# A change to a kernel

A Trainium2 kernel in raw Bass. Each change is traced through the code before it is run; then its result is given, and at the end why.

## The inputs

From the reference program:

~~~python
D_MODEL = 1024
BATCH = 1
SEQ = 256
DEPTH = 4
DEC_BATCH = 8
DEC_SEQ = 4
PAST_LEN = 1024
PAGE_SIZE = 128
N_MIXERS = 3
N_SSD = (DEPTH + 2) // 3
N_SWA = (DEPTH + 1) // 3
N_DIFF = DEPTH // 3
D_FF = -((-8 * D_MODEL) // (3 * 256)) * 256
SSM_EXPAND = 2
D_INNER = SSM_EXPAND * D_MODEL
SSM_HEAD_DIM = 64
SSM_HEADS = D_INNER // SSM_HEAD_DIM
SSM_GROUPS = 4
D_STATE = 128
CONV_W = 4
CONV_DIM = D_INNER + 2 * SSM_GROUPS * D_STATE
SSM_IN_DIM = 2 * D_INNER + 2 * SSM_GROUPS * D_STATE + SSM_HEADS
SSD_CHUNK = 128
HEAD_DIM = 64
N_ATTN_HEADS = 12
NUM_BUCKETS = 32
MAX_DISTANCE = 2048
SWA_GROUPS = ((128, 1), (512, 4), (2048, 16))
SWA_HEADS_PER_GROUP = N_ATTN_HEADS // len(SWA_GROUPS)
DIFF_KV_HEADS = 4
DIFF_REP = N_ATTN_HEADS // DIFF_KV_HEADS
DIFF_V_DIM = 2 * HEAD_DIM
DIFF_QKV_DIM = N_ATTN_HEADS * 2 * HEAD_DIM + DIFF_KV_HEADS * 2 * HEAD_DIM + DIFF_KV_HEADS * DIFF_V_DIM
Q_BLOCK = 128
EPS = 1e-6
kernel_name = 'hybrid_ssd_dilated_diff_decoder_step'
~~~

The reference program's inputs, by name, type and shape:

~~~text
x_prompt: float32 [1, 256, 1024]
x_sample: float32 [8, 4, 1024]
state_ssm_conv: float32 [2, 8, 3, 3072]
state_ssm: float32 [2, 8, 32, 64, 128]
cache_swa_kv0: float32 [1, 8, 128, 2, 4, 64]
cache_swa_kv1: float32 [1, 8, 512, 2, 4, 64]
cache_swa_kv2: float32 [1, 8, 1024, 2, 4, 64]
cache_diff_k: float32 [1, 80, 128, 4, 2, 64]
cache_diff_v: float32 [1, 80, 128, 4, 128]
page_table: int32 [8, 8]
rel_bias: float32 [32, 12]
norm_mix: float32 [4, 1024]
norm_ffn: float32 [4, 1024]
ffn_w_in: float32 [4, 1024, 5632]
ffn_w_out: float32 [4, 2816, 1024]
ssm_w_in: float32 [2, 1024, 5152]
ssm_conv_w: float32 [2, 4, 3072]
ssm_conv_b: float32 [2, 3072]
ssm_dt_bias: float32 [2, 32]
ssm_a_log: float32 [2, 32]
ssm_d: float32 [2, 32]
ssm_norm: float32 [2, 2048]
ssm_w_out: float32 [2, 2048, 1024]
swa_w_qkv: float32 [1, 1024, 2304]
swa_q_norm: float32 [1, 64]
swa_k_norm: float32 [1, 64]
swa_w_out: float32 [1, 768, 1024]
diff_w_qkv: float32 [1, 1024, 2560]
diff_q_norm: float32 [1, 64]
diff_k_norm: float32 [1, 64]
diff_lambda: float32 [1, 4, 64]
diff_out_norm: float32 [1, 128]
diff_w_out: float32 [1, 1536, 1024]
~~~

## The kernel

This version passes the check below. Parts that the changes do not touch are left out, as marked.

~~~python
import math
from contextlib import ExitStack, contextmanager
import numpy as np
import concourse.bass as bass
from concourse import mybir
F32 = mybir.dt.float32
F32R = mybir.dt.float32r
I32 = mybir.dt.int32
ALU = mybir.AluOpType
ACT = mybir.ActivationFunctionType
AX = mybir.AxisListType
ds = bass.ds
P = 128
D_MODEL = 1024
DEPTH = 4
SEQ = 256
NB, T = 8, 4
NS = NB * T
TOK = SEQ + NS
KD = D_MODEL // P
D_FF = 2816
KF = D_FF // P
# ... lines 23 to 27 left out
D_INNER = 2048
CI = D_INNER // P
GROUPS = 4
# ... lines 31 to 36 stand in the diff
EXT = SEQ + CONV_W - 1 + NB * (T + CONV_W - 1)
EXTS = SEQ + CONV_W - 1
NH = 12
# ... lines 40 to 44 left out
QD_C = 12
LAM_INIT = 0.8 - 0.6 * math.exp(-0.3 * 2)
SWA_ORDER = (3, 4, 5, 0, 1, 2, 6, 7, 8)
DIFF_ORDER = (6, 7, 0, 1, 2, 3, 4, 5, 8, 9)
C_ID, C_ONE, C_BLK, C_ANTI, C_TRI, C_TRIS, C_SAME, C_BCOL, C_COMB, C_LATE, C_END = (
    0, 128, 256, 384, 512, 640, 768, 896, 904, 956, 1000)
V_MIX, V_FFN, V_SSM, V_DOUT, V_QK, V_CONV = 0, 32, 64, 96, 97, 128
SB_END = 229344
XH_AT, XL_AT = SB_END - 8 * TOK * KD, SB_END - 4 * TOK * KD
W_AT = XH_AT - 16 * SLOT
G_AT = W_AT - 4 * TOK * 16
# ... lines 56 to 59 left out
        self.sem, self.step, self.base, self.seen = nc.alloc_semaphore(name), step, 0, 0
        Signal.every.append(self)
    def inc(self):
        self.seen += self.step * Signal.times
        return self.step
    def at(self, n):
        return n * self.step + self.base
@contextmanager
def repeat(eng, n):
    before = Signal.times
# ... lines 70 to 74 left out
    def __init__(self, n, kk, jj, loads, first_width=None):
        self.n, self.kk, self.jj, self.loads = n, kk, jj, loads
        self.width = kk * jj * P
        self.first_width = first_width or self.width
def columns(w, kk, jj, col0=0):
# ... lines 80 to 92 left out
def down_halves(w):
    wv, kk = w.rearrange("(k p) n -> p k n", p=P), KF // 2
# ... lines 95 to 100 left out
def build_program(nc, A, O):
# ... lines 102 to 128 left out
    ps = stack.enter_context(nc.psum_tensor("ps", [P, 8, 512], F32))
    ident, ones, blk64 = (cst[:, c:c + P] for c in (C_ID, C_ONE, C_BLK))
# ... lines 131 to 136 left out
    idr, id2, after = sb0("idr", [P, P], F32R), sb0("id2", [P, HEADS], F32R), sb0("after", [P, TOK], F32R)
    stream = dict(block=0, out=0, prep=0, norm=0)
# ... lines 139 to 141 left out
    x_done, xh_ready, xl_ready = S("x_done"), S("x_hi_ready"), S("x_lo_ready")
    sq_done, acc_done, sum_done, ln_done, rs_done = (
        S(n) for n in ("x_squared", "squares_added", "squares_summed", "mean_logged", "rstd_ready"))
    def load_block(sp, lin, i, g, wait=True):
# ... lines 146 to 148 left out
        for dst, src in lin.loads(i, raw[:, slot, :]):
            sp.dma_start(dst, src).then_inc(raw_loaded[slot].sem, 16)
    def split_hi(act, g, width):
        if g in split["hi"]:
            return
        split["hi"].add(g)
        s = g % 2
        act.wait_ge(raw_loaded[s].sem, (g // 2 + 1) * 32)
        if g >= 2:
            act.wait_ge(blocks_done.sem, g - 1)
        act.activation(wts["hi"][:, s, 0:width], raw[:, s, 0:width], ACT.Copy).then_inc(hi_ready.sem, 1)
    def split_lo(dve, g, width):
        if g in split["lo"]:
            return
        split["lo"].add(g)
        s = g % 2
        dve.wait_ge(hi_ready.sem, g + 1)
        if g >= 2:
# ... lines 167 to 189 stand in the diff
                for j, out in enumerate(outs):
                    for x_ in (seg.hi, seg.lo):
                        pe.matmul(out, W[0][:, kk, j, :], x_[:, k, :], stop=False,
# ... lines 193 to 199 stand in the diff
                    mm = pe.matmul(out, W[1][:, kk, j, :], seg.hi[:, k, :], start=False,
                                   stop=(part == parts - 1 and end), skip_group_check=True)
# ... lines 202 to 209 stand in the diff
        def __init__(self, lin, hi, lo, ready, ready_at, read, halves=1, places=None, banks=None):
            self.lin, self.hi, self.lo, self.ready, self.ready_at, self.halves = lin, hi, lo, ready, ready_at, halves
            if lin.jj == 2 and stream["out"] % 2:
                stream["out"] += 1
            self.b0, o0 = stream["block"], stream["out"]
# ... lines 215 to 228 left out
    oh16 = nc.alloc_sbuf_tensor_at("oh16", [P, 16, TOK], F32R, offset=XH_AT)
    G = nc.alloc_sbuf_tensor_at("G", [P, 16, TOK], F32, offset=G_AT)
    ol16 = nc.alloc_sbuf_tensor_at("ol16", [P, 16, TOK], F32R, offset=G_AT)
    split = {"hi": set(), "lo": set()}
    def prepare(n, gain, th=None, tl=None):
        th, tl = th or xh, tl or xl
        def act_part(act, c):
            act.wait_ge(x_done.sem, 8 * n + c + 1)
            act.activation(th[:, c, :], x[:, c, :], ACT.Identity, scale=vec[:, 0, gain + c:gain + c + 1]).then_inc(
                xh_ready.sem, 1)
        def dve_part(dve, c):
            dve.wait_ge(x_done.sem, 8 * n + c + 1)
# ... lines 241 to 244 left out
        def pool_part(pool, c):
            pool.wait_ge(x_done.sem, 8 * n + c + 1)
# ... lines 247 to 254 left out
    def rstd(n):
# ... lines 256 to 258 left out
        def act_part(act):
# ... lines 260 to 265 left out
            act.activation(rx[:, 1, :], rx[:, 0, :], ACT.Exp, scale=-0.5).then_inc(rs_done.sem, 1)
# ... lines 267 to 270 left out
    def roots_table(act):
        if tables["now"] != "roots":
            act.preload_act_table_set("natural_log_exp_and_others")
        tables["now"] = "roots"
    def gates_table():
        tables["now"] = "gates"
    def gates_ahead(act):
        if tables["now"] != "gates":
            act.preload_act_table_set("silu_and_others")
        tables["now"] = "gates"
    def rs_cols(a, b, n=1):
# ... lines 282 to 293 stand in the diff
        stream["norm"] += 1
        with phase() as (block, sb):
            xh2, xl2 = sb("xh2", [P, KD, TOK], F32R), sb("xl2", [P, KD, TOK], F32R)
            hh, hl = sb("hh", [P, KF, TOK], F32R), sb("hl", [P, KF, TOK], F32R)
# ... lines 298 to 306 stand in the diff
                       lambda k: hid_lo.at(k + 1), lambda c: (x_done, 8 * n_next + c + 1), halves=2)
            segs = (out, up, down)
            total = sum(s.lin.n for s in segs)
            prep_act, prep_dve, prep_pool = prepare(n_out, V_FFN + layer * KD, xh2, xl2)
            if next_gain is not None:
# ... lines 312 to 317 stand in the diff
                    if s.b0 <= at < s.b0 + s.lin.n:
                        return s.lin.width
                return nxt.first_width if nxt and at == out.b0 + total else 0
            @block.sync
            def _(sp):
                for seg in segs:
                    for i in range(2 if seg is out else 0, seg.lin.n):
                        load_block(sp, seg.lin, i, seg.b0 + i)
                for i in range(2 if nxt else 0):
# ... lines 327 to 336 stand in the diff
                    split_hi(act, out.b0 + i + 2, width_ahead(out, i))
                rs_act(act)
                for i in range(KF):
                    split_hi(act, up.b0 + i + 2, width_ahead(up, i))
# ... lines 341 to 345 left out
                    act.activation(hh[:, i, :], gh[:, r, :], ACT.Copy).then_inc(hid_hi.sem, hid_hi.inc())
                for i in range(2 * KD):
                    if i % 2 and next_gain is not None:
                        next_act(act, i // 2)
                    if width_ahead(down, i):
# ... lines 351 to 360 stand in the diff
                        c, o = i * jj + j, out.bank(i, j)
                        dve.tensor_tensor(x[:, c, :], x[:, c, :], ps[:, o, 0:TOK], ALU.add).then_inc(x_done.sem, 1)
                    for j in range(jj):
                        prep_dve(dve, i * jj + j)
                    split_lo(dve, out.b0 + i + 2, width_ahead(out, i))
# ... lines 366 to 380 left out
                for i in range(2 * KD):
                    c = i // 2
                    if i % 2:
                        down.done(dve, i)
                        dve.tensor_tensor(x[:, c, :], x[:, c, :], ps[:, down.bank(i), 0:TOK], ALU.add).then_inc(
                            x_done.sem, 1)
# ... lines 387 to 391 left out
            def _(pool):
# ... lines 393 to 402 left out
                for c in range(KD if next_gain is not None else 0):
                    next_pool(pool, c)
# ... lines 405 to 411 stand in the diff
                    block_mm(pe, up, i)
                for i in range(2 * KD):
                    block_mm(pe, down, i)
    def gain_after(layer):
        return V_MIX + (layer + 1) * KD if layer + 1 < DEPTH else None
# ... lines 417 to 422 left out
        for cache, dst, row, to, n in kept_rows(which):
# ... lines 424 to 432 left out
    dist_tab = nc.dram_tensor("dist_tab", (4, NH, 512), F32, kind="Internal").ap()
    loaded = S("loaded", 16)
    turned, moved, made = S("turned"), S("moved"), S("made")
    made2, tab_made, tab_moved, tab_stored = S("buffers_filled"), S("tables_made"), S("tables_moved"), S("stored", 16)
    def setup(nxt):
# ... lines 438 to 441 left out
        with phase() as (block, sb):
# ... lines 443 to 469 left out
            def _(sp):
# ... lines 471 to 481 left out
            def _(pool):
# ... lines 483 to 485 left out
            def _(pe):
# ... lines 487 to 514 left out
            def _(act):
# ... lines 516 to 531 left out
            def _(dve):
# ... lines 533 to 569 left out
    def finish():
        stored = S("stored", 16)
        with phase() as (block, sb):
# ... lines 573 to 575 left out
            def _(pe):
# ... lines 577 to 583 left out
            def _(dve):
# ... lines 585 to 590 left out
            def _(sp):
# ... lines 592 to 601 left out
    def ssd_first(layer):
        w = A["ssm_w_in"][layer // 3]
        first, rest = columns(w, KD, 1, col0=SSM_IN - P), columns(w, KD, 2, col0=D_INNER)
        return Linear(2, KD, 2, lambda i, slot: first(0, slot) if i == 0 else rest(i - 1, slot), KD * P)
    def ssd(layer, nxt):
        i_ssd = layer // 3
        w = A["ssm_w_in"][i_ssd]
        out_first = Linear(KD, CI, 1, columns(A["ssm_w_out"][i_ssd], CI, 1))
# ... lines 610 to 612 left out
        PAIRS, EARLY = CI // 2, 4
        with phase() as (block, sb):
            stT, tail = sb("stT", [P, CX, NB, 3]), sb("tail", [P, CX, 1 + NB, 3])
# ... lines 616 to 620 left out
            dtk, adk, arg, dec = (G[:, 8 + n, 96:96 + k * HEADS].rearrange("p (k h) -> p k h", h=HEADS)
# ... lines 622 to 624 left out
            acHL, cb = sb("acHL", [P, TOK], F32R), sb("cb", [P, GROUPS, TOK])
# ... lines 626 to 673 left out
            bc_seg = Seg(Linear(EARLY, KD, 2, columns(w, KD, 2, col0=2 * D_INNER)), xh, xl, xl_ready, x_ready,
                         lambda o: (xb_scaled, xb_scaled.at(2 * (1 + o // 2) + 2)),
                         places=[b0 + 2 + i for i in range(EARLY)], banks=lambda i, j: 2 * (i % 2) + j)
            g0 = b0 + 2 + EARLY
# ... lines 678 to 681 left out
            z_seg = Seg(Linear(PAIRS, KD, 2, columns(w, KD, 2)), xh, xl, xl_ready, x_ready,
                        lambda o: (z_scaled, z_scaled.at(o // 2 + 1)),
                        places=[g0 + 2 * i + 1 for i in range(PAIRS - 1)] + [g0 + CI - 2],
# ... lines 685 to 691 stand in the diff
                    return (dt_seg, x_seg)[m], 0
                if m < 2 + EARLY:
                    return bc_seg, m - 2
                k = m - 2 - EARLY
                if k == CI - 2:
                    return z_seg, PAIRS - 1
                return (z_seg, k // 2) if k % 2 else (x_seg, k // 2 + 1)
# ... lines 699 to 717 left out
            def _(sp):
# ... lines 719 to 732 left out
                for m in range(2, 4):
                    seg, i = block_of(m)
# ... lines 735 to 738 left out
                for m in range(4, 9):
                    seg, i = block_of(m)
                    load_block(sp, seg.lin, i, b0 + m)
                for k in range(CI + 2):
                    m = k + 9
                    if b0 + m <= last:
                        seg, i = block_of(m)
# ... lines 746 to 765 left out
                for r in range(2):
                    sp.wait_ge(f_out[r].sem, f_out[r].at(PAIRS // 2))
                sp.wait_ge(stored.sem, stored.at(6))
            @block.tensor
            def _(pe):
# ... lines 771 to 792 left out
                for t, n in TILES:
                    until, all_ = (tri, ones) if t < 2 else (tris, same)
                    pe.matmul(ps[:, 6, 32 * t:32 * t + 32], until[0:n, :], adk[0:n, t, :], start=True, stop=True)
                    pe.matmul(ps[:, 6, 96 + 32 * t:128 + 32 * t], all_[0:n, :], adk[0:n, t, :], start=True, stop=True)
# ... lines 797 to 809 stand in the diff
                        mm = pe.transpose(ps[0:n, 7 - 2 * (g % 2), t * P:(t + 1) * P], BC[:, g, cols_of(t)], ident)
                    mm.then_inc(b_turned.sem, b_turned.inc())
                def products_cb(g):
                    pe.wait_ge(conv_ready.sem, conv_ready.at(EARLY + 1))
                    if g == 0:
                        pe.wait_ge(b_moved.sem, b_moved.at(2 * GROUPS))
# ... lines 816 to 823 left out
                def turn_x(c):
# ... lines 825 to 827 left out
                    else:
                        pe.wait_ge(updated.sem, updated.at(NB * (c - 1)))
                        pe.wait_ge(cb_ready.sem, cb_ready.at(2 * GROUPS))
                    for t, n in TILES:
                        mm = pe.transpose(ps[0:n, 4, t * P:(t + 1) * P], xr[:, c % 4, cols_of(t)], ident)
                    mm.then_inc(x_turned.sem, x_turned.inc())
                def spread(h):
                    c = h // 2
# ... lines 836 to 841 stand in the diff
                    if h % 2:
                        pe.wait_ge(ea_ready.sem, ea_ready.at(c + 1))
                    out = ps[:, 6, 0:TOK]
                    pe.matmul(out, id2[:, h:h + 1].to_broadcast([P, P]), acHL[:, :], start=True, stop=False,
# ... lines 846 to 848 left out
                def spread_chunk(c):
                    pe.wait_ge(chunk_rows.sem, chunk_rows.at(c + 1))
                    pe.matmul(ps[:, 6, TOK:TOK + P + NS],
                              idp[:, c % 2, :], acHL[:, P:TOK], start=True, stop=True, skip_group_check=True).then_inc(
                        ea_spread.sem, ea_spread.inc())
                def turn_state(c, half):
                    if half == 0:
# ... lines 856 to 858 left out
                        if c == 0:
                            pe.wait_ge(b_moved.sem, b_moved.at(2 * GROUPS))
# ... lines 861 to 864 left out
                def sums_of_chunk(c):
# ... lines 866 to 874 left out
                def outer_half(c, half):
                    pe.wait_ge(bm_ready.sem, bm_ready.at(c // 4 + 1))
                    pe.wait_ge(us_lo.sem, us_lo.at(c + 1))
                    pe.wait_ge(us_hi.sem, us_hi.at(2 * c + 2))
                    pe.wait_ge(xu_ready.sem, xu_ready.at(min(3 * (c + 2), 3 * CI)))
                    pe.wait_ge(updated.sem, updated.at(NB * c + 4 * half))
                    pe.matmul(ps[:, 4, :], US[:, c % 2, :], Bm[:, 4 * half:4 * half + 4, :],
                              start=True, stop=True).then_inc(outer.sem, outer.inc())
                def y_state(c):
# ... lines 884 to 891 left out
                def y_inside(c):
# ... lines 893 to 902 left out
                def y_across(c):
                    pe.wait_ge(s0_moved.sem, s0_moved.at(c + 1))
                    pe.matmul(ps[:, 7, TOK:TOK + P], S0[:, :], BC[:, GROUPS + c // 4, P:2 * P],
                              start=True, stop=True, skip_group_check=True).then_inc(yoff_mm.sem, yoff_mm.inc())
                def sum_squares(g, chunks):
# ... lines 908 to 910 left out
                                       stop=(c == 4 * g + 3), skip_group_check=True)
                    if c == 4 * g + 3:
# ... lines 913 to 953 stand in the diff
                    more(L)
                    turn_x(k)
                    more(L, 3)
                    spread(2 * k)
# ... lines 958 to 969 left out
                    turn_state(k, 1)
                    more(L)
                    y_across(k - 1)
                    if k % 4 == 2 and k >= 6:
# ... lines 974 to 993 stand in the diff
                pool.memset(ext[:, :, :, 0:3], 0.0).then_inc(zeroed.sem, zeroed.inc())
                pool.memset(sp_[:, 0, 64:96], 0.0).then_inc(zeroed.sem, zeroed.inc())
# ... lines 996 to 998 left out
                def spread_c():
                    pool.wait_ge(padded.sem, padded.at(5))
                    pool.wait_ge(conv_ready.sem, conv_ready.at(EARLY + 1))
                    own = Cz.rearrange("p g b n -> p g (b n)")
# ... lines 1003 to 1007 left out
                def conv_ends(n):
# ... lines 1009 to 1016 left out
                    pool.tensor_copy(tail[:, conv_cols(n), 0, :], ext[:, r, :, SEQ:SEQ + 3]).then_inc(
                        tail_ready.sem, tail_ready.inc())
                    pool.tensor_copy(tail[:, conv_cols(n), 1:1 + NB, :], samples(ext, r)[:, :, :, T:T + 3]).then_inc(
# ... lines 1020 to 1035 left out
                for k in range(CI):
                    what, n = drained_in(k)
# ... lines 1038 to 1048 left out
            def _(act):
                def taps(n):
# ... lines 1051 to 1059 left out
                def silu(n):
# ... lines 1061 to 1072 left out
                def silu_z(s):
                    act.wait_ge(z_scaled.sem, z_scaled.at(s + 1))
                    gates_table()
                    act.activation(Zs[:, s % 2, :, :], Zs[:, s % 2, :, :], ACT.Silu).then_inc(z_ready.sem, z_ready.inc())
                def ahead(g):
                    if g <= last + 2:
                        split_hi(act, g, out_first.width if g > last else (KD if g == b0 else 2 * KD) * P)
# ... lines 1080 to 1083 left out
                act.activation(ea[:, 0:1], a_log, ACT.Exp).then_inc(a_exp.sem, a_exp.inc())
# ... lines 1085 to 1089 left out
                act.activation(sp_[:, 2, :], sp_[:, 1, :], ACT.Exp, scale=-1.0).then_inc(soft_exp.sem, soft_exp.inc())
                ahead(b0 + 4)
                taps(1)
                silu(0)
# ... lines 1094 to 1108 stand in the diff
                    act.activation(Bt[:, :, g * P:(g + 1) * P], ps[:, bank, 0:2 * P], ACT.Copy).then_inc(
                        b_moved.sem, b_moved.inc())
                    act.activation(Bs[:, g * P:(g + 1) * P], ps[0:NS, bank, 2 * P:3 * P], ACT.Copy).then_inc(
                        b_moved.sem, b_moved.inc())
                def split_b():
                    act.wait_ge(b_moved.sem, b_moved.at(2 * GROUPS))
                    for q in (0, 1):
                        act.activation(BtS[q * NS:(q + 1) * NS, :], Bs[:, :], ACT.Copy).then_inc(bs_hi.sem, bs_hi.inc())
                def move_cb():
                    act.wait_ge(zeroed.sem, zeroed.at(3))
                    for g in range(GROUPS):
                        bank = 7 - 3 * (g % 2)
                        act.wait_ge(cb_mm.sem, cb_mm.at(g + 1))
                        act.activation(cb[:, g, 0:SEQ], ps[:, bank, 0:SEQ], ACT.Copy).then_inc(cb_ready.sem, cb_ready.inc())
                        act.activation(cb[0:NS, g, SEQ:TOK], ps[0:NS, bank, SEQ:TOK], ACT.Copy).then_inc(
                            cb_ready.sem, cb_ready.inc())
                def split_u(c):
                    act.wait_ge(xu_ready.sem, xu_ready.at(3 * (c + 1)))
                    if c >= 2:
                        act.wait_ge(outer.sem, outer.at(2 * c - 2))
                    for q in (0, 2):
                        act.activation(US[q * NS:(q + 1) * NS, c % 2, :], XU[0:NS, c % 2, 6, :], ACT.Copy).then_inc(
                            us_hi.sem, us_hi.inc())
                def move_state(c, half):
                    act.wait_ge(h_turned.sem, h_turned.at(2 * c + half + 1))
                    act.wait_ge(ys_mm.sem, ys_mm.at(c))
                    act.activation(HT[:, 4 * half:4 * half + 4, :], ps[:, 5, :], ACT.Copy).then_inc(
                        h_moved.sem, h_moved.inc())
                def move_s0(c):
                    act.wait_ge(fs_mm.sem, fs_mm.at(c + 1))
                    act.wait_ge(yoff_mm.sem, yoff_mm.at(c))
                    act.activation(S0[:, :], ps[:, 5, 0:P], ACT.Copy).then_inc(s0_moved.sem, s0_moved.inc())
                def move_fs(c):
                    if c >= 4:
                        act.wait_ge(f_out[c // 2 % 2].sem, f_out[c // 2 % 2].at(c // 4))
                    act.activation(Fs[:, c % 4, :], ps[:, 5, P:2 * P], ACT.Copy).then_inc(fs_moved.sem, fs_moved.inc())
                def move_ys(c):
# ... lines 1146 to 1153 left out
                def pick_rows(c):
                    if c >= 2:
                        act.wait_ge(ea_spread.sem, ea_spread.at(c - 1))
                    act.activation(idp[:, c % 2, :].rearrange("p (h n) -> p h n", h=2),
                                   id2[:, 2 * c:2 * c + 2].bitcast(F32).unsqueeze(2).to_broadcast([P, 2, 64]),
                                   ACT.Copy).then_inc(chunk_rows.sem, chunk_rows.inc())
                def decay_chunk(c):
                    act.wait_ge(ea_spread.sem, ea_spread.at(c + 1))
                    if c >= 2:
                        act.wait_ge(off_scaled.sem, off_scaled.at(c - 1))
                        act.wait_ge(updated.sem, updated.at(NB * (c - 1)))
                    roots_table(act)
                    act.activation(EA[:, c % 2, :], ps[:, 6, TOK:TOK + P + NS], ACT.Exp).then_inc(
                        ea_ready.sem, ea_ready.inc())
                def decay(h):
# ... lines 1169 to 1177 left out
                def square(c):
                    act.wait_ge(gated.sem, gated.at(c + 1))
                    if c >= 4:
                        act.wait_ge(sq_summed.sem, sq_summed.at(c // 4))
                    act.activation(sq[:, c % 4, :], G[:, c, :], ACT.Square).then_inc(squared.sem, squared.inc())
                def root(g):
# ... lines 1184 to 1191 left out
                    act.activation(rs[:, 1, :], rs[:, 0, :], ACT.Exp, scale=-0.5).then_inc(y_rstd.sem, y_rstd.inc())
                def move_tail(q):
                    act.wait_ge(tl_mm.sem, tl_mm.at(q + 1))
                    act.wait_ge(conv_ready.sem, conv_ready.at(CX // 2))
                    act.wait_ge(gated.sem, gated.at(CI - 2))
# ... lines 1197 to 1268 stand in the diff
                n_soft = [0]
                def step(ins):
                    ins.then_inc(soft.sem, soft.inc())
                    n_soft[0] += 1
                    dve.wait_ge(soft.sem, soft.at(n_soft[0]))
                def ahead(g):
                    if g <= last + 2:
                        split_lo(dve, g, out_first.width if g > last else (KD if g == b0 else 2 * KD) * P)
                def scale_xb(n):
                    seg, i = (bc_seg, n - 1) if pair_of(n) is None else (x_seg, pair_of(n))
# ... lines 1279 to 1291 left out
                def more_taps(n):
# ... lines 1293 to 1382 left out
                def scale_z(s):
                    z_seg.done(dve, s)
                    if s >= 2:
                        dve.wait_ge(gated.sem, gated.at(2 * s - 2))
                    b = z_seg.bank(s)
                    dve.tensor_tensor(Zs[:, s % 2, :, :], ps[:, b:b + 2, 0:TOK], rs_cols(0, TOK, 2), ALU.mult).then_inc(
                        z_scaled.sem, z_scaled.inc())
                def spread_x(c):
# ... lines 1391 to 1404 left out
                def split_u(c):
                    dve.wait_ge(us_hi.sem, us_hi.at(2 * c + 1))
                    if c >= 2:
                        dve.wait_ge(outer.sem, outer.at(2 * c - 2))
                    dve.tensor_tensor(US[NS:2 * NS, c % 2, :], XU[0:NS, c % 2, 6, :], US[0:NS, c % 2, :].bitcast(F32),
                                      ALU.subtract).then_inc(us_lo.sem, us_lo.inc())
                def split_b():
                    dve.wait_ge(bs_hi.sem, bs_hi.at(1))
                    dve.tensor_tensor(BtS[2 * NS:3 * NS, :], Bs[:, :], BtS[0:NS, :].bitcast(F32),
                                      ALU.subtract).then_inc(bs_lo.sem, bs_lo.inc())
                def update(c, half):
# ... lines 1416 to 1426 left out
                def take(c):
# ... lines 1428 to 1442 left out
                def gate(c):
                    dve.wait_ge(z_ready.sem, z_ready.at(c // 2 + 1))
                    dve.wait_ge(off_added.sem, off_added.at(c + 1))
                    dve.tensor_tensor(G[:, c, :], yt[:, c % 3, :], Zs[:, c // 2 % 2, c % 2, :], ALU.mult).then_inc(
                        gated.sem, gated.inc())
                def norm(g):
# ... lines 1449 to 1451 left out
                    for c in range(4 * g, 4 * g + 4):
                        at = V_SSM + i_ssd * CI + c
# ... lines 1454 to 1460 stand in the diff
                    if what == "x":
                        scale_xb(n)
                    else:
                        scale_z(n)
# ... lines 1465 to 1470 stand in the diff
                        gate(k - 3)
                        gate(k - 2)
# ... lines 1473 to 1499 stand in the diff
    hsq, hsum, hmean, hrstd, hnormed = (S(n) for n in ("head_squares", "head_sumsq", "head_mean", "head_rstd",
                                                      "heads_normed"))
    hankel_in, bias_turned, bias_moved, gains = (S(n, s) for n, s in (("hankel_loaded", 16), ("bias_turned", 1), ("bias_moved", 1), ("gains", 1)))
    def norm_heads(block, sb, X, nq, nk, vq, within=blk64, width=HD, scale=HD ** -0.5):
# ... lines 1504 to 1507 left out
        def act_part(act):
            for a, b in groups:
                act.activation(sq[:, a:b, :], X[:, a:b, :], ACT.Square).then_inc(hsq.sem, hsq.inc())
            for k, (a, b) in enumerate(groups):
# ... lines 1512 to 1516 left out
                act.activation(rs[:, a:b, :], sq[:, a:b, :], ACT.Exp, scale=-0.5).then_inc(hrstd.sem, hrstd.inc())
# ... lines 1518 to 1550 left out
    def project(lin, order, X, KV, BT, nq, nk, vq, kinds, bias_at, nxt, Kz=None, ptab=None, load_keys=None):
# ... lines 1552 to 1554 left out
        seg = Seg(lin, xh, xl, xl_ready, lambda k: 8 * n_x + k + 1, lambda o: (out_read, out_read.at(o // 2 * 2 + 2)))
        N, normed, keys = lin.n, (nq + nk) // 2, nk // 2
        with phase() as (block, sb):
# ... lines 1558 to 1568 left out
            def _(sp):
                for kind, h0, h1 in kinds:
                    for tile, off in ((0, P), (1, 0)):
                        src = bass.AP(dist_tab.tensor, (kind * NH + h0) * 512 + off, [[1, P], [512, h1 - h0], [1, P]])
# ... lines 1573 to 1584 left out
            if Kz is not None:
                @block.gpsimd
                def _(pool):
# ... lines 1588 to 1596 left out
            def _(act):
                def square(i):
                    act.wait_ge(out_read.sem, out_read.at(2 * i + 2))
                    act.activation(sq[:, i % 2, :, :], X[:, chunks(i), :], ACT.Square).then_inc(hsq.sem, hsq.inc())
                def root(i):
# ... lines 1602 to 1625 left out
            def _(dve):
# ... lines 1627 to 1661 left out
            def _(pe):
# ... lines 1663 to 1709 left out
    def swa(layer, nxt):
# ... lines 1711 to 1714 left out
        OT = memO.enter_context(nc.sbuf_tensor(f"OT_L{layer}", [P, 6, TOK], F32))
# ... lines 1716 to 1719 left out
        J = 4
# ... lines 1721 to 1739 left out
        with phase() as (block, sb):
# ... lines 1741 to 1743 left out
            KT = sb("KT", [P, J, 2, 512])
# ... lines 1745 to 1784 left out
            def _(sp):
# ... lines 1786 to 1808 left out
            def _(pool):
# ... lines 1810 to 1831 left out
            def _(pe):
# ... lines 1833 to 1993 left out
            def move(eng, copy, kind, q, p):
                n = at[kind, q, p]
                eng.wait_ge(piece_turned.sem, piece_turned.at(n + 1))
                if kind == "key":
                    part, j, cc = p // 8, p % 8 // 2, p % 2
                    width = 384 if part else 512
# ... lines 2000 to 2208 left out
    def diff(layer, nxt):
# ... lines 2210 to 2213 left out
        OT = memO.enter_context(nc.sbuf_tensor(f"OT_L{layer}", [P, QD_C, TOK], F32))
        X = keep("QKV", [P, QD_C + KV_C, TOK])
        out_first = Linear(KD, QD_C, 1, columns(A["diff_w_out"][0], QD_C, 1))
# ... lines 2217 to 2237 left out
        with phase() as (block, sb):
            W, N_KEYS = NH * T, PAST + NS
            Vp = sb("Vp", [P, 2, NPAGES, KVH * P])
            KT = sb("KT", [P, KVH, 512])
# ... lines 2242 to 2247 left out
            PT, OS = sb("PT", [P, NPAGES + 1, P]), sb("OS", [P, P])
# ... lines 2249 to 2650 left out
        for layer in range(DEPTH):
# ... lines 2652 to 2681 left out
    parts = []
# ... lines 2683 to 2689 left out
    parts = np.concatenate(parts, axis=2)
# ... lines 2691 to 2711 left out
def kernel(**inputs):
# ... lines 2713 to 2716 left out
    for name in _INS + list(shape_constants()):
        a = np.ascontiguousarray(inputs[name] if name in inputs else shape_constants()[name])
        arrays[f"in_{name}"] = a
        A[name] = nc.dram_tensor(f"in_{name}", a.shape, mybir.dt.from_np(a.dtype), kind="ExternalInput").ap()
# ... lines 2721 to 2725 left out
~~~

## The check

Each version is built for the chip and then run in the instruction-level simulator with its race detector on. The run must end, and the outputs must be finite and agree with the reference within bounds. A version can fail by a data race, a semaphore race, a deadlock, NaN or inf, wrong values, a read of memory that it has not written, or a refusal by the build. The simulator fills memory that was never written with NaN and refuses most reads of bytes that still belong to an earlier tile. The race detector takes semaphore waits and drains, with what follows from them, as order. Queue order serves between TensorE's matmuls and transposes, except in the row-tile case below; on another engine it does not order a compute instruction's write after an earlier compute instruction's read, whatever the distance. It also counts as data races, when nothing orders them, two engines on one PSUM bank and 32-partition quadrant, reads included; two matmuls from different row tiles of one tiling mode into one bank and quadrant; and two Pool instructions in which different Q7 cores both read or both write the same 16 partitions, the cores being counted from each operand's start partition. A wait on an engine's compute instruction covers its earlier compute instructions. Most reads of SBUF or PSUM bytes last written under another tensor's name are refused, padding included.

## Change 1, to the kernel above

~~~diff
--- before.py
+++ after.py
@@ -31,6 +31,7 @@
 N_STATE = 128
 CONV_W = 4
 CX = CI + 2 * GROUPS
+TAIL = 12
 CONV_DIM = CX * P
 SSM_IN = D_INNER + CONV_DIM + 32
 HEADS = 32
@@ -167,23 +168,24 @@
             dve.wait_ge(blocks_done.sem, g - 1)
         dve.tensor_tensor(wts["lo"][:, s, 0:width], raw[:, s, 0:width],
                           wts["hi"][:, s, 0:width].bitcast(F32), ALU.subtract).then_inc(lo_ready.sem, 1)
-    def block_pieces(pe, seg, i):
+    def block_pieces(pe, seg, i, span=None):
         lin, g = seg.lin, seg.g(i)
         s = g % 2
         W = [wts[n][:, s, 0:lin.width].rearrange("p (k j n) -> p k j n", k=lin.kk, j=lin.jj) for n in ("hi", "lo")]
         part, parts = i % seg.halves, seg.halves
         ks = range(part * lin.kk, (part + 1) * lin.kk)
+        k0, k1 = span or (0, lin.kk)
         banks = [seg.bank(i, j) for j in range(lin.jj)]
         outs = [ps[:, b, 0:TOK] for b in banks]
-        if part == 0:
+        if part == 0 and k0 == 0:
             for j, b in enumerate(banks):
                 if b in bank_free:
                     pe.wait_ge(bank_free[b][0].sem, bank_free[b][1])
                 bank_free[b] = seg.read[i // parts * lin.jj + j]
         pe.wait_ge(hi_ready.sem, g + 1)
         def stretch(kk):
-            return range(kk, min(kk + 4, lin.kk)) if kk % 4 == 0 else ()
-        for first in range(lin.kk):
+            return range(kk, min(kk + 4, k1)) if kk % 4 == 0 else ()
+        for first in range(k0, k1):
             for kk in stretch(first):
                 k = ks[kk]
                 pe.wait_ge(seg.ready.sem, seg.ready_at(k))
@@ -193,7 +195,7 @@
                                   start=(part == 0 and kk == 0 and x_ is seg.hi), skip_group_check=True)
             yield
         pe.wait_ge(lo_ready.sem, g + 1)
-        for first in range(lin.kk):
+        for first in range(k0, k1):
             for kk in stretch(first):
                 k, end = ks[kk], kk == lin.kk - 1
                 for j, out in enumerate(outs):
@@ -202,8 +204,8 @@
                 if end:
                     mm.then_inc(blocks_done.sem, 1)
             yield
-    def block_mm(pe, seg, i):
-        for _ in block_pieces(pe, seg, i):
+    def block_mm(pe, seg, i, span=None):
+        for _ in block_pieces(pe, seg, i, span):
             pass
     bank_free = {}
     class Seg:
@@ -282,12 +284,17 @@
         return rx[:, 1:2, a:b].broadcast_to([P, n, b - a])
     def source_hi(act, src, c):
         act.activation(oh16[:, c, :], src[:, c, :], ACT.Copy).then_inc(src_hi.sem, src_hi.inc())
-    def source_lo(dve, ol, src, c):
-        dve.wait_ge(src_hi.sem, src_hi.at(c + 1))
+    def source_lo(dve, ol, src, c, n=None):
+        n = c + 1 if n is None else n
+        if n > 0:
+            dve.wait_ge(src_hi.sem, src_hi.at(n))
         dve.tensor_tensor(ol[:, c, :], src[:, c, :], oh16[:, c, :].bitcast(F32), ALU.subtract).then_inc(
             src_lo.sem, src_lo.inc())
     src_hi, src_lo = S("src_hi"), S("src_lo")
-    def chain(layer, first, src, next_gain, nxt, ready=False):
+    def out_seg(first, ol):
+        n = stream["prep"]
+        return Seg(first, oh16, ol, src_lo, lambda k: src_lo.at(k + 1), lambda c: (x_done, 8 * n + c + 1))
+    def chain(layer, first, src, next_gain, nxt, begun=None):
         n_out, n_next = stream["prep"], stream["prep"] + 1
         stream["prep"] += 1 if next_gain is None else 2
         n_rs = stream["norm"]
@@ -298,9 +305,11 @@
             sg, gt, ut, gh = (sb(n, [P, 2, TOK]) for n in ("sg", "gt", "ut", "gh"))
             gate_scaled, silu_ready, gated_ready, hid_hi, hid_lo = (
                 S(n) for n in ("gate_scaled", "silu_ready", "gated_ready", "hidden_hi", "hidden_lo"))
+            ready = begun is not None
             ol = ol16 if ready else sb("ol", [P, first.kk, TOK], F32R)
-            out = Seg(first, oh16, ol, src_lo, lambda k: src_lo.at(0 if ready else k + 1),
-                      lambda c: (x_done, 8 * n_out + c + 1))
+            out = begun or out_seg(first, ol)
+            if ready:
+                out.ready_at = lambda k: src_lo.at(0)
             up = Seg(ffn_first(layer), xh2, xl2, xl_ready, lambda k: 8 * n_out + k + 1,
                      lambda o: (out_read, out_read.at(o // 2 + 1)))
             down = Seg(Linear(2 * KD, KF // 2, 1, down_halves(A["ffn_w_out"][layer])), hh, hl, hid_lo,
@@ -312,6 +321,7 @@
                 next_act, next_dve, next_pool = prepare(n_next, next_gain)
             rs_pe, rs_act, rs_wait = rstd(n_rs)
             jj = first.jj
+            own = 0 if ready else 2
             def width_ahead(seg, i):
                 at = seg.b0 + i + 2
                 for s in segs:
@@ -327,10 +337,10 @@
                     load_block(sp, nxt, i, out.b0 + total + i)
             @block.scalar
             def _(act):
-                for i in range(2):
-                    split_hi(act, out.b0 + i, first.width)
-                for c in range(0 if ready else first.kk):
+                split_hi(act, out.b0, first.width)
+                for c in range(own, 0 if ready else first.kk):
                     source_hi(act, src, c)
+                split_hi(act, out.b0 + 1, first.width)
                 for i in range(first.n):
                     for j in range(jj):
                         prep_act(act, i * jj + j)
@@ -351,10 +361,16 @@
                         split_hi(act, down.b0 + i + 2, width_ahead(down, i))
             @block.vector
             def _(dve):
-                for i in range(2):
-                    split_lo(dve, out.b0 + i, first.width)
                 for c in range(0 if ready else first.kk):
-                    source_lo(dve, ol, src, c)
+                    if c < own:
+                        dve.tensor_copy(oh16[:, c, :], src[:, c, :]).then_inc(made.sem, made.inc())
+                        dve.wait_ge(made.sem, made.at(c + 1))
+                    source_lo(dve, ol, src, c, c + 1 - own)
+                    if c == min(5, first.kk - 1):
+                        split_lo(dve, out.b0, first.width)
+                if ready:
+                    split_lo(dve, out.b0, first.width)
+                split_lo(dve, out.b0 + 1, first.width)
                 for i in range(first.n):
                     out.done(dve, i)
                     for j in range(jj):
@@ -405,7 +421,7 @@
             @block.tensor
             def _(pe):
                 for i in range(first.n):
-                    block_mm(pe, out, i)
+                    block_mm(pe, out, i, (TAIL, first.kk) if ready and i < 2 else None)
                 block_mm(pe, up, 0)
                 rs_pe(pe)
                 for i in range(1, KF):
@@ -685,7 +701,8 @@
                         banks=lambda i, j: (0 if i == PAIRS - 1 else 2) + j)
             last = g0 + CI - 2
             stream["block"] = last + 1
-            stream["out"] += -stream["out"] % 4
+            stream["out"] += -stream["out"] % 4 + 2
+            out = out_seg(out_first, ol16)
             rs_pe, rs_act, rs_wait = rstd(n_rs)
             def block_of(m):
                 if m < 2:
@@ -797,13 +814,10 @@
                     mm = pe.matmul(ps[0:HEADS, 7, t * P:t * P + n], adk[0:n, t, :], until[0:n, 0:n],
                                    start=True, stop=True)
                 mm.then_inc(sums_mm.sem, sums_mm.inc())
-                block_mm(pe, bc_seg, 2)
-                block_mm(pe, bc_seg, 3)
                 def turn_b(g):
                     if g == 0:
                         pe.wait_ge(conv_ready.sem, conv_ready.at(3))
                         pe.wait_ge(strow_moved.sem, strow_moved.at(1))
-                        pe.wait_ge(ac_lo.sem, ac_lo.at(1))
                     if g >= 2:
                         pe.wait_ge(b_moved.sem, b_moved.at(2 * g - 2))
                     for t, n in TILES:
@@ -836,6 +850,7 @@
                     pe.wait_ge(e_ready.sem, e_ready.at(3 * h))
                     if h == 0:
                         pe.wait_ge(dec_args.sem, dec_args.at(2))
+                        pe.wait_ge(ac_lo.sem, ac_lo.at(1))
                         pe.wait_ge(padded.sem, padded.at(5))
                     if h % 2 == 0 and c >= 7:
                         pe.wait_ge(y_logged.sem, y_logged.at((c - 3) // 4))
@@ -913,41 +928,50 @@
                         mm.then_inc(sq_summed.sem, sq_summed.inc())
                 def turn_tail(q):
                     pe.wait_ge(tail_ready.sem, tail_ready.at(CX))
-                    if q in (2, 3):
+                    if q < 2:
                         pe.wait_ge(z_scaled.sem, z_scaled.at(PAIRS))
-                    if q >= 4:
-                        pe.wait_ge(tl_moved.sem, tl_moved.at(q - 3))
+                    else:
+                        pe.wait_ge(tl_moved.sem, tl_moved.at(q - 1))
                     for k in range(4):
-                        mm = pe.transpose(ps[0:27, (q + 2) % 4, k * P:(k + 1) * P], tail[:, 4 * q + k, :, :], ident)
+                        mm = pe.transpose(ps[0:27, q % 2, k * P:(k + 1) * P], tail[:, 4 * q + k, :, :], ident)
                     mm.then_inc(tl_mm.sem, tl_mm.inc())
                 def more(L, n=1):
                     for _ in range(n):
                         next(L, None)
+                block_mm(pe, bc_seg, 2)
+                spread(0)
+                spread_chunk(0)
+                L = block_pieces(pe, bc_seg, 3)
+                more(L, KD)
+                spread(1)
+                more(L, KD + 1)
                 L = block_pieces(pe, *block_of(2 + EARLY))
                 more(L)
                 turn_x(0)
-                more(L)
                 turn_b(0)
-                more(L)
                 turn_b(1)
-                more(L)
-                spread(0)
-                spread_chunk(0)
-                more(L)
+                more(L, 4)
                 turn_b(2)
-                more(L)
                 turn_b(3)
-                more(L, 2)
+                more(L, 4)
                 turn_state(0, 0)
-                more(L, 3)
-                spread(1)
-                more(L, 2)
+                more(L, 4)
                 turn_state(0, 1)
                 more(L, 4)
                 for g in range(GROUPS):
                     products_cb(g)
-                for k in range(1, CI):
-                    L = block_pieces(pe, *block_of(2 + EARLY + k)) if k < CI - 1 else iter(())
+                def out_begun():
+                    for k in range(0, TAIL, 4):
+                        parts = [block_pieces(pe, out, i, (k, k + 4)) for i in range(2)]
+                        for _ in range(2):
+                            for part in parts:
+                                for _ in range(4):
+                                    next(part, None)
+                                yield
+                        for part in parts:
+                            next(part, None)
+                for k in range(1, CI - 1):
+                    L = block_pieces(pe, *block_of(2 + EARLY + k))
                     more(L)
                     y_state(k - 1)
                     sums_of_chunk(k - 1)
@@ -974,20 +998,42 @@
                         g = k // 4 - 1
                         pe.wait_ge(e_ready.sem, e_ready.at(6 * k + 6))
                         sum_squares(g, range(4 * g, 4 * g + 4))
-                    if k == CI - 1:
-                        turn_tail(0)
-                        turn_tail(1)
+                L, k = out_begun(), CI - 1
+                y_state(k - 1)
+                sums_of_chunk(k - 1)
+                turn_x(k)
+                spread(2 * k)
+                spread_chunk(k)
+                outer_half(k - 1, 0)
+                turn_state(k, 0)
+                more(L)
+                spread(2 * k + 1)
+                more(L)
+                y_inside(k - 1)
+                outer_half(k - 1, 1)
+                more(L, 2)
+                turn_state(k, 1)
+                y_across(k - 1)
+                more(L, 2)
                 y_state(CI - 1)
                 sums_of_chunk(CI - 1)
                 outer_half(CI - 1, 0)
+                turn_tail(0)
+                turn_tail(1)
                 outer_half(CI - 1, 1)
                 y_inside(CI - 1)
                 y_across(CI - 1)
+                more(L, 2)
                 pe.wait_ge(e_ready.sem, e_ready.at(3 * HEADS))
                 pe.wait_ge(ea_ready.sem, ea_ready.at(CI))
+                turn_tail(2)
+                turn_tail(3)
+                more(L, 2)
+                turn_tail(4)
+                turn_tail(5)
+                more(L, 1)
                 sum_squares(GROUPS - 1, (CI - 4, CI - 3))
-                for q in range(2, 6):
-                    turn_tail(q)
+                more(L)
                 sum_squares(GROUPS - 1, (CI - 2, CI - 1))
             @block.gpsimd
             def _(pool):
@@ -1094,15 +1140,6 @@
                 ahead(b0 + 5)
                 taps(2)
                 silu(1)
-                act.wait_ge(sums_mm.sem, sums_mm.at(1))
-                act.activation(acHL[0:HEADS, :], ps[0:HEADS, 7, 0:TOK], ACT.Copy).then_inc(
-                    ac_hi.sem, ac_hi.inc())
-                act.wait_ge(dec_args.sem, dec_args.at(2))
-                roots_table(act)
-                act.activation(dec[:, :, :], arg[:, :, :], ACT.Exp).then_inc(dec_ready.sem, dec_ready.inc())
-                ahead(b0 + 6)
-                taps(3)
-                silu(2)
                 def move_b(g):
                     act.wait_ge(b_turned.sem, b_turned.at(g + 1))
                     bank = 7 - 2 * (g % 2)
@@ -1197,72 +1234,100 @@
                     to = (ec.rearrange("p a b c d -> p (a b c d)")[0:27, q * 512:(q + 1) * 512] if q < 4 else
                           stT.rearrange("p a b c -> p (a b c)")[0:27, 0:512] if q == 4 else
                           Zs[:, 0].rearrange("p a b -> p (a b)")[0:27, 0:512])
-                    act.activation(to, ps[0:27, (q + 2) % 4, :], ACT.Copy).then_inc(tl_moved.sem, tl_moved.inc())
+                    act.activation(to, ps[0:27, q % 2, :], ACT.Copy).then_inc(tl_moved.sem, tl_moved.inc())
+                act.wait_ge(sums_mm.sem, sums_mm.at(1))
+                act.activation(acHL[0:HEADS, :], ps[0:HEADS, 7, 0:TOK], ACT.Copy).then_inc(
+                    ac_hi.sem, ac_hi.inc())
                 pick_rows(0)
-                for k in range(CI):
+                act.wait_ge(dec_args.sem, dec_args.at(2))
+                roots_table(act)
+                act.activation(dec[:, :, :], arg[:, :, :], ACT.Exp).then_inc(dec_ready.sem, dec_ready.inc())
+                decay_chunk(0)
+                decay(0)
+                taps(3)
+                ahead(b0 + 6)
+                decay(1)
+                silu(2)
+                ahead(g0 + 1)
+                silu(EARLY - 1)
+                taps(EARLY)
+                for g in range(GROUPS):
+                    move_b(g)
+                move_state(0, 0)
+                silu(EARLY)
+                split_u(0)
+                split_b()
+                pick_rows(1)
+                move_state(0, 1)
+                move_cb()
+                for k in range(1, CI - 1):
                     what, n = drained_in(k)
                     ahead(g0 + k + 1)
                     if k % 4 == 3 and k >= 7:
                         root(k // 4 - 1)
-                    if k == 0:
-                        for g in range(GROUPS):
-                            move_b(g)
-                    else:
-                        move_s0(k - 1)
-                        move_fs(k - 1)
-                        move_ys(k - 1)
+                    move_s0(k - 1)
+                    move_fs(k - 1)
+                    move_ys(k - 1)
                     if what == "x":
                         taps(n)
                     else:
                         silu_z(n)
                     roots_table(act)
-                    if k == 0:
-                        split_u(0)
-                        split_b()
-                        pick_rows(1)
                     decay_chunk(k)
                     decay(2 * k)
                     move_state(k, 0)
-                    if k >= 1:
-                        split_u(k)
-                    if 1 <= k < CI - 1:
-                        pick_rows(k + 1)
+                    split_u(k)
+                    pick_rows(k + 1)
                     decay(2 * k + 1)
-                    if k == 0:
-                        silu(EARLY - 1)
-                        silu(n)
                     if k % 2 == 0 and k >= 4:
                         square(k - 4)
                         square(k - 3)
                     if k % 2:
                         gates_ahead(act)
                     move_state(k, 1)
-                    if what == "x" and k >= 1:
+                    if what == "x":
                         silu(n)
-                    if k == 0:
-                        move_cb()
                 def out_hi(c):
                     if c == 0:
                         act.wait_ge(blocks_done.sem, last + 1)
                     act.wait_ge(normed.sem, normed.at(c + 1))
                     source_hi(act, G, c)
-                move_tail(0)
-                move_tail(1)
-                square(CI - 4)
-                square(CI - 3)
+                k = CI - 1
+                ahead(g0 + k + 1)
+                root(GROUPS - 2)
+                move_s0(k - 1)
+                move_fs(k - 1)
+                move_ys(k - 1)
+                decay_chunk(k)
+                decay(2 * k)
+                move_state(k, 0)
+                split_u(k)
+                for c in range(4):
+                    out_hi(c)
+                decay(2 * k + 1)
+                gates_ahead(act)
+                move_state(k, 1)
+                silu_z(PAIRS - 1)
+                for c in range(4, 8):
+                    out_hi(c)
                 move_s0(CI - 1)
                 move_fs(CI - 1)
                 move_ys(CI - 1)
-                for c in range(4):
+                square(CI - 4)
+                square(CI - 3)
+                move_tail(0)
+                move_tail(1)
+                square(CI - 2)
+                for c in range(8, TAIL):
                     out_hi(c)
-                for q in range(2, 6):
-                    move_tail(q)
-                for c in range(4, 8):
-                    out_hi(c)
-                square(CI - 2)
                 square(CI - 1)
+                roots_table(act)
+                move_tail(2)
+                move_tail(3)
                 root(GROUPS - 1)
-                for c in range(8, CI):
+                move_tail(4)
+                move_tail(5)
+                for c in range(TAIL, CI):
                     out_hi(c)
             @block.vector
             def _(dve):
@@ -1454,7 +1519,7 @@
                         dve.scalar_tensor_tensor(out=G[:, c, :], in0=G[:, c, :], scalar=vec[:, 0, at:at + 1],
                                                  in1=rs[:, 1, :], op0=ALU.mult, op1=ALU.mult).then_inc(
                             normed.sem, normed.inc())
-                for k in range(CI):
+                for k in range(CI - 1):
                     what, n = drained_in(k)
                     if k >= 2:
                         take(k - 2)
@@ -1465,6 +1530,7 @@
                     spread_x(k)
                     ahead(g0 + k + 1)
                     if k == 0:
+                        more_taps(n)
                         split_u(0)
                         split_b()
                     if k % 2 and k >= 3:
@@ -1473,27 +1539,41 @@
                     if k >= 1:
                         update(k - 1, 0)
                         split_u(k)
-                    if what == "x":
+                    if what == "x" and k >= 1:
                         more_taps(n)
                     if k in (8, 12):
                         norm(k // 4 - 2)
                     if k >= 1:
                         update(k - 1, 1)
+                k = CI - 1
+                take(k - 2)
+                scale_z(PAIRS - 1)
+                spread_x(k)
+                gate(k - 3)
+                gate(k - 2)
+                update(k - 1, 0)
+                split_u(k)
+                for c in range(4):
+                    source_lo(dve, ol16, G, c)
+                ahead(g0 + k + 1)
+                update(k - 1, 1)
+                norm(GROUPS - 2)
                 take(CI - 2)
+                for c in range(4, 8):
+                    source_lo(dve, ol16, G, c)
                 gate(CI - 2)
                 update(CI - 1, 0)
                 update(CI - 1, 1)
-                norm(GROUPS - 2)
-                for c in range(4):
+                for c in range(8, TAIL - 2):
                     source_lo(dve, ol16, G, c)
                 take(CI - 1)
                 gate(CI - 1)
-                for c in range(4, 8):
+                for c in range(TAIL - 2, TAIL):
                     source_lo(dve, ol16, G, c)
                 norm(GROUPS - 1)
-                for c in range(8, CI):
+                for c in range(TAIL, CI):
                     source_lo(dve, ol16, G, c)
-        chain(layer, out_first, G, gain_after(layer), nxt, ready=True)
+        chain(layer, out_first, G, gain_after(layer), nxt, begun=out)
     stored = S("stored", 16)
     flat = ps.rearrange("p b n -> p (b n)")
     kv_rows = lambda ap, b: ap[0, b].rearrange("w k h d -> w (k h d)")
~~~

### Trace

1. Hunks in order.
 - `TAIL = 12`.
 - `block_pieces`/`block_mm` gain `span` (K range, bank wait only at `k0 == 0`).
 - `source_lo` gains `n`; `out_seg` is new; `chain` takes `begun`.
 - `chain` ACT/DVE: `own` chunks of `oh16` are copied by DVE with `made`; the splits are reordered. `chain` PE: blocks 0 and 1 run only K 12..15.
 - `ssd`: `stream["out"]` shifts by 2, and `out` is built there.
 - PE start: `bc_seg` 2 and 3 move after the helpers; spread(0)/spread(1) come earlier; the `ac_lo` wait moves.
 - `turn_tail` moves from banks (q+2)%4 to q%2. The PE tail is unrolled with `out_begun`.
 - ACT: `ac_hi`, `dec`, `taps(3)`, `silu(2)` and the k=0 trip are unrolled; tail rewritten; `move_tail` bank changed.
 - DVE: `more_taps` is earlier at k=0; tail unrolled with `source_lo`.

2. `span` by hand. For (0,4), `first` runs 0..3 and `stretch(0)` gives 0..3, the others nothing, so there are four hi yields and four lo yields. For (12,16), `stretch(12)` gives 12..15. `start` needs `kk == 0`, so it is set once per bank. `end` needs kk 15, so `blocks_done` rises only in `chain`. Each product of hi·hi, hi·lo and lo·hi occurs once over spans 0-4, 4-8, 8-12, 12-16. With no span, the range is 0..kk as before.

3. `out_begun` yields four times for each of k=0,4,8: twelve in all. The calls in the tail are 1+1+2+2+2+2+1+1 = 12. After the twelfth, the last part has had eight `next` calls, so every matmul is out; the closing `next(part, None)` would issue nothing. No partial product is lost.

4. Blocks at the start. For `bc_seg` 3, `more(L, KD)` plus `more(L, KD + 1)` makes 17 calls for 16 yields. For block `2 + EARLY`, 1+4+4+4+4 = 17. Both complete, and `blocks_done` counts on.

5. Banks of the new segment. Does anything still hold banks 2 and 3? `stream["out"]` becomes 2 mod 4, which fits banks 2 and 3 for i=0,1; the body of `bank` is left out. z blocks 0..6 use 2+j, and z block 7 uses 0+j. The wait `bank_free[b]` is taken at k0=0 and refers to z 6's `z_scaled.at(7)`, done in trip k=14. `turn_tail` moved off 2 and 3 to 0 and 1. Its q<2 waits `z_scaled.at(PAIRS)`, the last reader of those banks; q=2 waits `tl_moved.at(1)`, q=3 at 2, q=4 at 3, q=5 at 4. Each is exactly the previous ACT read of that bank. The Trainium skill's PSUM page says that engines on one bank and quadrant must be kept apart by semaphore; these waits do so.

6. Do the partial sums survive into `chain`? The PSUM page makes `first_mm` clear only its own bank. No later start in the printed ssd tail names bank 2 or 3. `sum_squares`' bank is in left-out lines. In `chain` the first matmuls are the K 12..15 remainder, and `out.ready_at` becomes `src_lo.at(0)`.

7. `oh16` begins at `XH_AT` and its 16 chunks cover 8·TOK·KD bytes, the two areas named by `XH_AT` and `XL_AT`. Could ACT overwrite `xh` while PE reads it? `out_hi(0)` waits `blocks_done` at last+1, so every input projection has finished. `ol16` shares G: `source_lo` waits `src_hi.at(c+1)`, and that ACT instruction read G[c] after `normed.at(c+1)`. The matmuls wait `src_lo.at(k+1)`, and no gate or norm touches chunk c afterwards.

8. Deadlock in the tail, first `more(L)`: PE needs src_lo 4. DVE reaches it after `split_u(15)`, which needs ACT's `split_u(15)`. ACT gets there through `decay(30)` and `move_state(15,0)`, whose spread(30) and turn_state(15,0) precede this `more` on PE. `out_hi(0..3)` needs normed 4, set at k=8. ACT's `decay(31)` then needs spread(31), issued just after. No cycle.

9. Middle of the tail: hi of k=4 needs src_lo 8. DVE first does `ahead(g0+16)`, `update(14,1)`, `norm(2)`, `take(14)`; PE has already issued outer_half(14,1), y_inside(14) and y_across(14). The lo stretch needs `lo_ready` last+3, given by that `ahead` after source_lo(0..3), which precede it. ACT reaches `out_hi(4..7)` after turn_state(15,1), issued earlier.

10. End of the tail: hi of k=8 needs src_lo 12, where chunks 10 and 11 follow `gate(15)`. That follows y_across(15), issued earlier. Chunks 8 and 9 need `out_hi(8)`, after `square(14)` which needs gate(14); DVE does gate(14) before. `move_tail(2)` follows `square(15)`, needing gate(15); turn_tail(2) is already issued. `root(3)` precedes `move_tail(4)`; PE's sum_squares does not wait for that move. `norm(3)` then releases out_hi(12..15).

11. Start of ssd: spread(0) overwrites bank 6 behind `dec_args.at(2)`, and reads `acHL` behind `ac_lo.at(1)` and `padded.at(5)`. The removed wait in `turn_b` protected bank 7; spread(0) precedes it on PE and takes the same wait. Spread(1) waits `e_ready.at(3)` and `ea_ready.at(1)`, both from ACT before `taps(3)`. ACT's `ahead(b0 + 6)` needs bc 2 done, issued before spread(0).

12. ACT now has `taps(3)` before `ahead(b0 + 6)`. If DVE's `split_lo` of b0+6 stood ahead of its scaling for n=3, or ahead of `ac_lo`, a cycle would form. Those DVE lines (1293 to 1382) are left out, as are the bodies of `taps` and `decay`. The printed DVE loop scales before `ahead`, which gives no cycle if the prelude is alike. This stays open.

13. Trip k=0: ACT `silu(EARLY)` now precedes `split_u(0)`. DVE's `more_taps(n)` moved before its `split_u(0)`, which waits `us_hi`, so that cycle is removed. PE `products_cb` waits conv_ready 5, given by that silu, which needs turn_state(0,0), issued earlier. turn_b(2) needs move_b(0), whose predecessors `silu(EARLY-1)` and `taps(EARLY)` need only finished blocks.

14. `chain` not ready: c=0,1 pass n=-1 and 0, so no `src_hi` wait; DVE wrote `oh16` itself and waits `made.at(c+1)`. c=2 passes 1, matching ACT's first `source_hi(2)`. `split_lo(out.b0)` at c=5 needs hi done first on ACT. PE's `src_lo.at(k+1)` covers the DVE copies, and through `src_hi` the ACT ones. An F32R output from DVE of an SBUF fp32 tensor is legal; the subtract takes its bitcast, so hi+lo restores the value. `made` must be rebased per phase, as `base` suggests; that line is left out.

15. ACT and DVE splits: k=15's `ahead(g0+16)` is last+2 and waits blocks_done last+1, finished in PE trip 14. `chain` then skips both blocks, and slot s of `wts` stays until blocks_done.

16. Weighing. No printed line gives a fault. The open risk is a deadlock in the opening order of step 12, with a smaller risk of an unordered access in moved `decay` calls. The riskiest new access is the matmul on `oh16`/`ol16` during ssd, closed by `pe.wait_ge(seg.ready.sem, seg.ready_at(k))` and `out_hi`'s `blocks_done` wait. The forecast is a pass.

Verdict before the run: it passes the check (chance of passing: 71 in 100).

### Result

The version deadlocked.

~~~text
DeadlockException: Deadlock detected!
simulate(): machine quiescent with 10 timeline(s) still parked — deadlock:
  Core 0: DVE waits for PE, PE waits for DVE.
  Core 0: DVE is stuck at I-10783 (TensorTensor, kernel.py:378): blocks_done (Sem104) is 78 and must be >= 79. PE I-11409 (Matmult, kernel.py:202) would add 1, but comes 37 instructions after I-11366, where PE is stuck; 162 more instructions would add to it.
  Core 0: PE is stuck at I-11366 (EventSemaphore, just before kernel.py:194): x_done (Sem106) is 28 and must be >= 41. DVE I-10783 (TensorTensor, kernel.py:378) would add 1, but DVE is stuck at it; 43 more instructions would add to it.
  Core 0: SP is stuck at I-10364 (DMACopy, kernel.py:151): weights_lo_ready (Sem103) is 80 and must be >= 81. DVE I-10793 (TensorTensor, kernel.py:169) would add 1, but comes 7 instructions after I-10783, where DVE is stuck; 160 more instructions would add to it.
  Core 0: ACT is stuck at I-10504 (Activation, kernel.py:239): x_done (Sem106) is 28 and must be >= 29. DVE I-10783 (TensorTensor, kernel.py:378) would add 1, but DVE is stuck at it; 43 more instructions would add to it.
  Core 0: PL is stuck at I-11128 (Tenso
~~~

## Trying a fix

PE holds a bank wait for x_done 41; x_done is 28. ACT at line 239 waits for 29, which is 8 * 3 + 4 + 1, so this chain has n_out 3 and four chunks are added. chain first runs stream["prep"] += 2, making it 5, and only then calls out_seg, which reads stream["prep"]. Its read entry for chunk 0 becomes 8 * 5 + 1 = 41 instead of 25. PE reuses that bank and parks; DVE awaits block 79, which PE still has to compute; ACT and SP follow. The PL line is cut. The change set this off by moving n into out_seg. A repair must give the reader count of the chain's own preparation. Passing n explicitly mends both orders; ssd calls before the increment and keeps stream["prep"].

~~~diff
--- before.py
+++ after.py
@@ -292,6 +292,5 @@
             src_lo.sem, src_lo.inc())
     src_hi, src_lo = S("src_hi"), S("src_lo")
-    def out_seg(first, ol):
-        n = stream["prep"]
+    def out_seg(first, ol, n):
         return Seg(first, oh16, ol, src_lo, lambda k: src_lo.at(k + 1), lambda c: (x_done, 8 * n + c + 1))
     def chain(layer, first, src, next_gain, nxt, begun=None):
@@ -308,5 +307,5 @@
             ready = begun is not None
             ol = ol16 if ready else sb("ol", [P, first.kk, TOK], F32R)
-            out = begun or out_seg(first, ol)
+            out = begun or out_seg(first, ol, n_out)
             if ready:
                 out.ready_at = lambda k: src_lo.at(0)
@@ -703,5 +702,5 @@
             stream["block"] = last + 1
             stream["out"] += -stream["out"] % 4 + 2
-            out = out_seg(out_first, ol16)
+            out = out_seg(out_first, ol16, stream["prep"])
             rs_pe, rs_act, rs_wait = rstd(n_rs)
             def block_of(m):
~~~

The wait becomes x_done 25, already reached at 28, so PE can compute the block that DVE awaits. Segment order, banks and blocks stay as they were, and the count in ssd is unchanged. The first ssd layer evidently ended, so its opening order and tail did not deadlock. What remains is a second fault hidden behind this stop, in the later layers or in values compared only at the end. A pass is more likely than not. Chance of passing: 77 in 100.

The patched version passed the check.

The run confirms the cause: with `n_out` passed in, the deadlock is gone and no second fault shows; the patched version was not run on a chip. The patch cures the fault and gives up no part of the change. The explicit argument at the `ssd` call keeps the value it had. The body of `bank` is left out, but the bank's reuse is shown without it: the only wait on `x_done` before that matmul is `pe.wait_ge(bank_free[b][0].sem, bank_free[b][1])`, and 41 is the count that chunk 0 of this segment left in `bank_free`.

## Why change 1 failed

The deciding rule is the code's own semaphore arithmetic: a bank's release has to name a count that its reader reaches without the block that waits for it. Before the change the read target used `n_out`, a local taken before `stream["prep"]` grew, so the later increment could not touch it. A chip would hang too (not run): the Trainium skill's page on debugging hangs lists unsatisfiable semaphore waits as a cause.

The trace in hindsight. Step 14 walked `chain` with `ready` false and checked `source_lo`, `made`, the first `split_lo` and the `src_lo.at(k+1)` wait; it did not evaluate the segment's last argument, `lambda c: (x_done, 8 * n + c + 1)`. Step 1 recorded `out_seg` merely as new. Step 5 took up `bank_free[b]`, yet only for the early `ssd` segment, where n is right. The assumption was that the helper equals the removed expression, though the diff shows `n_out` in the removed lines and `stream["prep"]` in the helper.

Step 12 put the open deadlock risk in the opening order of `ssd`. The patched version leaves that order as it was and passes. Step 16's "No printed line gives a fault" was false.

To carry over. When an expression is moved into a helper that reads a mutable build-time counter, evaluate the counter at every call site, before and after its increment, and compare the resulting semaphore target with the old one.
